# A change to a kernel

A Trainium2 kernel in Tile. Each change is traced through the code before it is run; then its result is given, and at the end why.

## The inputs

From the reference program:

~~~python
D_MODEL = 1024
BATCH = 1
SEQ = 2048
DEPTH = 1
DEC_BATCH = 8
DEC_SEQ = 4
PAST_LEN = 4096
PAGE_SIZE = 128
D_MIX = D_MODEL
N_HEADS_ATT = 8
HEAD_DIM = 64
D_ATT = N_HEADS_ATT * HEAD_DIM
N_GROUPS_SGU = 8
SGU_GROUP_DIM = 64
D_SGU = N_GROUPS_SGU * SGU_GROUP_DIM
CHUNK = 128
BRANCHES = ((128, 1), (512, 4), (2048, 16))
WINDOW = max(w for w, _ in BRANCHES)
Q_BLOCK = 128
N_BUCKETS = 32
MAX_DISTANCE = WINDOW
D_FF = -(-8 * D_MODEL // (3 * 256)) * 256
D_IN = 3 * D_ATT + 2 * D_SGU
EPS = 1e-6
NEG_INF = -1e30
kernel_name = "hymba_dilated_sgu_decoder_step"
_drawn_inputs = setup_inputs
def setup_inputs(seed: int = 0) -> dict:
    key = jax.random.key(seed)
    ks = jax.random.split(key, 20)
    wb = min(WINDOW, PAST_LEN)
    f32 = jnp.float32
    nrm = lambda k, shape: jax.random.normal(k, shape, dtype=f32)
    return {
        "x_prompt": nrm(ks[0], (BATCH, SEQ, D_MODEL)),
        "x_sample": nrm(ks[1], (DEC_BATCH, DEC_SEQ, D_MODEL)),
        "cache_k_win": nrm(ks[2], (DEPTH, DEC_BATCH, wb, N_HEADS_ATT, HEAD_DIM)),
        "cache_v_win": nrm(ks[3], (DEPTH, DEC_BATCH, wb, N_HEADS_ATT, HEAD_DIM)),
        "norm1_g": 1.0 + 0.02 * nrm(ks[4], (DEPTH, D_MODEL)),
        "w_in": nrm(ks[5], (DEPTH, D_MODEL, D_IN)) * D_MODEL ** -0.5,
        "sgu_ln_g": 1.0 + 0.02 * nrm(ks[6], (DEPTH, D_SGU)),
        "sgu_ln_b": 0.02 * nrm(ks[7], (DEPTH, D_SGU)),
        "sgu_w": nrm(ks[8], (DEPTH, N_GROUPS_SGU, CHUNK, CHUNK)) * CHUNK ** -0.5,
        "sgu_b": 1.0 + 0.02 * nrm(ks[9], (DEPTH, N_GROUPS_SGU, CHUNK)),
        "w_out": nrm(ks[10], (DEPTH, D_MIX, D_MODEL)) * D_MIX ** -0.5,
        "norm2_g": 1.0 + 0.02 * nrm(ks[11], (DEPTH, D_MODEL)),
        "w_gate": nrm(ks[12], (DEPTH, D_MODEL, D_FF)) * D_MODEL ** -0.5,
        "w_up": nrm(ks[13], (DEPTH, D_MODEL, D_FF)) * D_MODEL ** -0.5,
        "w_down": nrm(ks[14], (DEPTH, D_FF, D_MODEL)) * D_FF ** -0.5,
        "rel_bias": 0.5 * nrm(ks[15], (N_BUCKETS, N_HEADS_ATT)),
        "final_g": 1.0 + 0.02 * nrm(ks[16], (D_MODEL,)),
    }
def setup_inputs(seed=0):
    import zlib
    import numpy as np
    out = dict(_drawn_inputs(seed))
    spreads = {}
    factors = {'norm1_g': 2.871,
     'sgu_ln_g': 2.743,
     'sgu_ln_b': 2.849,
     'sgu_b': 4.716,
     'norm2_g': 4.571,
     'final_g': 2.854}
    for name, (base, spread) in spreads.items():
        noise = np.random.default_rng([zlib.crc32(name.encode()), seed]).standard_normal(out[name].shape)
        drawn = base * np.exp(spread * noise) if base else spread * noise
        out[name] = jnp.asarray(drawn.astype(out[name].dtype))
    for name, factor in factors.items():
        out[name] = (out[name] * factor).astype(out[name].dtype)
    return out
~~~

## The kernel

This version passes the check below. Parts that the changes do not touch are left out, as marked.

~~~python
import math
from contextlib import ExitStack
import numpy as np
import concourse.bass as bass
import concourse.tile as tile
from concourse import mybir
from concourse._compat import with_exitstack
from concourse.masks import make_identity
F32 = mybir.dt.float32
F32R = mybir.dt.float32r
AF = mybir.ActivationFunctionType
OP = mybir.AluOpType
# ... lines 13 to 16 left out
P = 128
T = 2048
NT = T // P
D = 1024
KD = D // P
H = 8
C = 64
# ... lines 24 to 29 stand in the diff
WB = 2048
EPS = 1e-6
BIG = 3.0e38
SL = 352
RUN = P // NT
def dap(t, offset, pattern):
    return bass.AP(tensor=t.tensor, offset=t.offset + offset, ap=pattern)
class Plan:
    PHASES = ("early", "exp", "low", "scores", "turn", "mid", "values", "out", "misc", "store")
    def __init__(self):
        self.events = []
        self.n = 0
    def at(self, step, phase, fn, *args):
        self.events.append((step, self.PHASES.index(phase), self.n, fn, args))
        self.n += 1
    def run(self, end):
        now = sorted((v for v in self.events if v[0] < end), key=lambda v: v[:3])
        self.events = [v for v in self.events if v[0] >= end]
        for v in now:
            v[3](*v[4])
@with_exitstack
def hymba_step(ctx: ExitStack, tc: tile.TileContext, A: dict, O: dict):
    nc = tc.nc
    sync, act, dve, pool, pe = nc.sync, nc.scalar, nc.vector, nc.gpsimd, nc.tensor
# ... lines 54 to 60 stand in the diff
    pool_ = {}
    ring = [0, 1]
    def ps_s():
        return psum_s.tile([P, 2, 512], F32, name="ps_s", tag="s", bufs=2)
    def bank(which):
        return psum.tile([P, 512], F32, name="ps_%s%d" % ("ttoo"[which], which), tag="b%d" % which, bufs=1)
    def ps_m(which=None):
        if which is None:
            turn[3] = which = (turn[3] + 1) % 4
        return pool_["pm"].tile([P, 512], F32, name="ps_m%d" % which, tag="m%d" % which, bufs=1)
    def ps_o():
        turn[1] ^= 1
        return bank(2 + turn[1])
# ... lines 74 to 83 left out
    cat_d = dram.tile([D + DA, T], F32, name="cat_d")
    f_d = dram.tile([H, 2, T], F32, name="f_d")
    l12_d = dram.tile([H, 768], F32, name="l12_d")
    l3_d = dram.tile([H, 256], F32, name="l3_d")
    b_d = dram.tile([H, P, 768], F32, name="b_d")
# ... lines 89 to 98 stand in the diff
        return consts.tile([P, width], F32, name=tag, tag=tag, bufs=bufs)[:rows]
    def split_sb(hi, lo, src, eng_hi=None, eng_lo=None):
        if eng_hi is None:
            act.activation(hi, src, AF.Copy)
# ... lines 103 to 105 left out
    def newton(r, v):
        dve.reciprocal(r, r)
        if r.shape[-1] == 1:
            dve.tensor_scalar(v, v, r, r, op0=OP.mult, op1=OP.mult)
            dve.tensor_scalar(v, v, -0.5, 1.5, op0=OP.mult, op1=OP.add)
            dve.tensor_scalar(r, r, v, None, op0=OP.mult)
            return
        dve.tensor_mul(v, v, r)
        dve.tensor_mul(v, v, r)
        dve.tensor_scalar(v, v, -0.5, 1.5, op0=OP.mult, op1=OP.add)
        dve.tensor_mul(r, r, v)
# ... lines 117 to 122 left out
    at = plan.at
    ctx.enter_context(tc.manual_schedule(engines={ET.PE, ET.DVE, ET.Activation, ET.Pool, ET.SP}))
    rp = right.enter_context(tc.tile_pool(name="rp", bufs=1, side="right"))
    def zn_tile():
        return rp.tile([P, 512], F32, name="zn", tag="zn", bufs=3)
    def pair_tile(dtype=F32R):
        return rp.tile([P, 2, 512], dtype, name="pair", tag="pair", bufs=2)
    def wide_tile(name):
        return rp.tile([P, 4, 512], F32R, name=name, tag="wide", bufs=2)
    def raw_tile():
        return rp.tile([P, 512], F32, name="raw", tag="raw", bufs=RAW)
    RAW = 3
    xp = left.enter_context(tc.tile_pool(name="xp", bufs=8))
    wp = left.enter_context(tc.tile_pool(name="wp", bufs=8))
# ... lines 137 to 152 left out
    ORDER = ("qkugv", "ugqkv")
    COL = {"q": 0, "k": DA, "v": 2 * DA, "u": 3 * DA, "g": 4 * DA}
    W = {}
    def w_load(n):
        half, ki, k = n // (5 * KD), n // KD % 5, n % KD
        c0 = COL[ORDER[half][ki]]
# ... lines 159 to 162 left out
        wh = wp.tile([P, 512], F32R, name="wh", tag="wh")
# ... lines 164 to 166 left out
        r, k, wh = W.pop((n, "r")), n % KD, W[n][0]
        wl = wp.tile([P, 512], F32R, name="wl", tag="wl")
# ... lines 169 to 174 left out
    xn = {}
# ... lines 176 to 179 left out
        xn[t] = xn["two"][:, z:z + 2]
# ... lines 181 to 183 left out
        act.activation(x, x, AF.Square, accum_out=ss[:, t:t + 1])
# ... lines 185 to 219 left out
        mask["xn"] = quad_tile()[0:2 * SR, 0:2]
# ... lines 221 to 240 left out
        wh, wl = W[(half * 5 + ki) * KD + k]
# ... lines 242 to 255 left out
        act.activation(z, ps, AF.Copy, scale=(rstdn if key == "q" else rstd)[:, t:t + 1])
# ... lines 257 to 294 left out
        act.activation(src, src, AF.Copy, scale=r)
# ... lines 296 to 454 left out
        pp, nm, _ = unit["p", bg]
# ... lines 456 to 458 left out
        pp, _, _ = unit.pop(("p", bg))
# ... lines 460 to 466 left out
        bi = b % 4
# ... lines 468 to 475 left out
        bi = b % 4
        unit["z1"] = z1 = sp.tile([P, 2, ST * H], F32R, name="z1", tag="z1", bufs=1)
        src = pT[:, 2, bi].rearrange("p t h -> p (t h)")
# ... lines 479 to 504 left out
    def sample_out_c(b):
        unit["ao"] = ao = zn_tile()[0:ST]
# ... lines 507 to 513 stand in the diff
            xT[t] = (xp.tile([P, KD, P], F32R, name="xh", tag="xh"), xp.tile([P, KD, P], F32R, name="xl", tag="xl"))
        sync.dma_start(r, A["x_promptT"][z * 512:(z + 1) * 512, t * P:(t + 1) * P].rearrange("(k p) t -> p k t", p=P))
    def x_half_split(t, z):
        ks = slice(z * 4, z * 4 + 4)
# ... lines 518 to 521 left out
    first = [("w", 0), ("x", 0, 0), ("w", 1), ("w", 2), ("w", 3), ("x", 1, 0), ("x", 2, 0), ("w", 4), ("x", 0, 1), ("w", 5), ("x", 1, 1),
# ... lines 523 to 539 left out
    for t, s0, s1 in ((4, -1, 1), (5, -1, 2), (6, 3, 7), (7, 4, 9)):
# ... lines 541 to 670 left out
    ro = right.enter_context(tc.tile_pool(name="ro", bufs=1, side="right", reuse_waits="tile"))
    hev_stack = ExitStack()
    hev = hev_stack.enter_context(tc.tile_pool(name="hev", bufs=1, side="right", reuse_waits="tile"))
    def hsmall(tag, width, bufs, rows=P):
        return ro.tile([P, width], F32, name=tag, tag=tag, bufs=bufs)[:rows]
    def row_tile(name):
        return ro.tile([P, D], F32, name=name, tag="row", bufs=2)
# ... lines 678 to 685 left out
        for nm, w_, parts in (("qh", 0, (0, 0)), ("k", 1, (0, 1)), ("ql", 0, (1, 1))):
# ... lines 687 to 695 left out
            t_ = d["vb"] = value_tile(2 * h + 1)
# ... lines 697 to 699 left out
        t_ = d["vp"] = value_tile(2 * h)
# ... lines 701 to 705 left out
            t_ = d["vb"] = value_tile(2 * h + 1)
# ... lines 707 to 722 left out
        k0 = max(0, n - 4)
# ... lines 724 to 727 left out
        c0 = 512 - n1 * P
# ... lines 729 to 737 left out
        d, st, n, s, c0, w = (it[x] for x in ("d", "st", "n", "s", "c0", "w"))
# ... lines 739 to 751 left out
        hh = grp["ph"][:, slots, :]
# ... lines 753 to 768 left out
        for lo, p, hi in it["lo"]:
# ... lines 770 to 788 left out
        dst = obs[h][:, G * 512:(G + 1) * 512]
# ... lines 790 to 834 left out
        def __init__(self, h, st, eng):
            self.h, self.st, self.eng = h, st["t"], eng
# ... lines 837 to 840 left out
        def b(self):
            self.p = pt = ps_a()
            for z in range(2):
                pe.matmul(pt[:, z * NT:(z + 1) * NT], self.m[:, z].rearrange("p r m -> p (r m)"), sel_n, start=True, stop=True)
# ... lines 845 to 847 left out
        def __init__(self, stats, n0=0, n1=NT):
            self.h, self.t, self.n0, self.n, self.eng = stats.h, stats.st[:, :, n0:n1], n0, n1 - n0, stats.eng
# ... lines 850 to 874 left out
        def turn(self, place=None):
            self.p = pt = (place or ps_a)()
            pe.transpose(pt[0:2 * self.n, 0:P], self.w.rearrange("p a t -> p (a t)"), ident)
        def store(self, place=None):
            n = 2 * self.n
            rows = place()[0:n, 0:P] if place else ap_.tile([2 * NT, P], F32, name="fr", tag="fr", bufs=2)[0:n]
# ... lines 881 to 890 left out
        for z, t_ in enumerate(mf[h, ch]):
            sync.dma_start(t_, dap(f_d, (h * 2 + z) * T + ch * 512, [[0, P], [1, 512]]))
    def merge(h, ch, eng, part=None):
# ... lines 894 to 935 left out
    def load(h):
        next(loads[h])
# ... lines 938 to 978 left out
        for (y, ph), fn in zip(steps, "abc"):
            at(y, ph, lambda fn=fn: getattr(d["s"], fn)())
        return d
    def weights_of(d, steps, n0=0, n1=NT):
        w = {}
        at(*steps[0], lambda: w.update(w=Weights(d["s"], n0, n1)))
        for (y, ph), fn in zip(steps, "weights_a weights_b weights_c weights_d weights_e turn store".split()):
# ... lines 986 to 1049 left out
    lo = low.enter_context(tc.tile_pool(name="lo", bufs=1, reuse_waits="tile"))
    hod = left.enter_context(tc.tile_pool(name="hod", bufs=1, reuse_waits="tile"))
    hv = left.enter_context(tc.tile_pool(name="hv", bufs=1, reuse_waits="tile"))
    ap_ = left.enter_context(tc.tile_pool(name="attn", bufs=2, reuse_waits="tile"))
# ... lines 1054 to 1057 left out
    FC = 2
    TOK = (0, 4, 1, 3, 5, 2, 6)
    def fraw():
        return pool_["fw"].tile([P, 512], F32, name="fr", tag="fr", bufs=8)
    def op_tile():
        t_ = pool_["fg"].tile([P, 2, 512], F32R, name="op", tag="op", bufs=8)
        return t_[:, 0], t_[:, 1]
    def wide_pair(name):
        t_ = rp.tile([P, 2, 1024], F32R, name=name, tag="wide", bufs=2)
        return t_[:, 0], t_[:, 1]
    def ob_pair(name):
        t_ = lo.tile([P, 2, 1024], F32R, name=name, tag="ob", bufs=2)
        return t_[:, 0], t_[:, 1]
    def square_tile():
        return pair_tile(F32).rearrange("p a b -> p (a b)")
    pieces = [(src, dst, b, q) for src, dst in (("cache_k", "ks"), ("cache_v", "vs")) for b in range(SB) for q in range(8)]
    def roll(n):
        for src, dst, b, q in pieces[:n]:
            r0, r1 = q * 256, min((q + 1) * 256, WB - ST)
            sync.dma_start(O[dst][b, r0:r1, :], A[src][b, ST + r0:ST + r1, :])
        del pieces[:n]
    clock = [0]
    due, seq = {}, []
    def later(n, fn, *args, ahead=False):
        due[clock[0] + n, not ahead, len(seq)] = (fn, args)
        seq.append(0)
    def tick():
        clock[0] += 1
        while due and min(due)[0] <= clock[0]:
            fn, args = due.pop(min(due))
            fn(*args)
    class Block:
        def __init__(self, b0, b1):
            self.b0, self.nt = b0, b1 - b0
            self.last = b1 == NT
            self.rows = [P] * self.nt + ([SR] if self.last else [])
            self.w = 64 + (SR // 2 // self.nt if self.last else 0)
            self.acc, self.wo, self.cat, self.late, self.h, self.open, self.s1 = {}, {}, {}, {}, {}, {}, {}
            self.half1, self.xn = {}, {}
        def place(self):
            self.X = []
            for nm in ("xh2", "xl2"):
                t_ = fc.tile([P, 6 * 28 * 64], F32R, name=nm, tag=nm)
                self.X.append(t_[:, 0:self.nt * 28 * self.w].rearrange("p (i n) -> p i n", i=self.nt))
# ... lines 1102 to 1108 stand in the diff
        if B.rows[i] == P:
            t0 = (B.b0 + i) * P
            sync.dma_start(x, A["x_prompt"][t0:t0 + P, :])
# ... lines 1112 to 1119 left out
    def split_wo(B, half, s, place, eng_lo=None):
        B.wo[half, s] = wh, wl = place(s)
# ... lines 1122 to 1129 left out
    def load_cat(B, i, a, b, place=None):
        t0 = (B.b0 + i) * P
# ... lines 1132 to 1135 left out
        for dst, r0, n in ((cl[:, a:b], a * P, b - a), (ch[:, m:b], D + (m - 4) * P, b - m)):
            sync.dma_start(dst.bitcast(F32), cat_d[r0:r0 + n * P, t0:t0 + P].rearrange("(s p) t -> p s t", p=P))
        B.late[i] = (ch, cl)
    def split_cat(B, i, a=0, b=KD, staged=raw_tile):
# ... lines 1140 to 1145 left out
        for y0, y1, src in ((a, min(m, b), cl[:, a:min(m, b)].bitcast(F32)), (m, b, x)):
# ... lines 1147 to 1171 left out
    def rms_b(s1, n, more=None):
        if more is not None:
            dve.tensor_scalar(s1[:n, 0:1], s1[:n, 0:1], more[:n], None, op0=OP.add)
        dve.tensor_scalar(s1[:n, 1:2], s1[:n, 0:1], 1.0 / D, EPS, op0=OP.mult, op1=OP.add)
        act.activation(s1[:n, 2:3], s1[:n, 1:2], AF.Sqrt)
    def rms_c(s1, n):
        v, r = s1[:n, 1:2], s1[:n, 2:3]
        newton(r, v)
        return r
    def norm2_half(B, i, junk=None):
        B.s1[i] = s1 = fl.tile([P, 4], F32, name="s1", tag="s1", bufs=6)
        act.activation(zn_tile() if junk is None else junk, B.acc[i][:, 0:512], AF.Square, accum_out=s1[:, 0:1])
    def norm2_square(B, i, junk):
        n = B.rows[i]
        s1 = B.s1.get(i)
        if s1 is not None:
            act.activation(B.X[0][:, i, 0:512] if junk is None else junk, B.acc[i][:, 512:1024], AF.Square, accum_out=s1[:, 3:4])
# ... lines 1189 to 1202 stand in the diff
            xn = B.xn.pop(i)
            pts = self.pts = []
            for kk in range(2):
                pt = ps_t()
                for k in range(4):
                    c0 = (kk * 4 + k) * P
                    pe.transpose(pt[:, k * P:k * P + n], xn[:n, c0:c0 + P], ident[:n, :n])
                pts.append(pt.rearrange("p (k t) -> p k t", k=4)[:, :, 0:n].rearrange("p k (z t) -> p z k t", z=2))
# ... lines 1211 to 1217 stand in the diff
        def first(self):
            hi, lo_ = self.to
            (b11, b12), (b21, b22) = ((p_[:, 0], p_[:, 1]) for p_ in self.pts)
            (t1, t2), (t3, t4) = ((s_[:, 0], s_[:, 1]) for s_ in self.sums)
            act.activation(t4, b12, AF.Copy)
# ... lines 1223 to 1239 left out
        for z, eng in enumerate((act, dve)):
# ... lines 1241 to 1246 left out
    def norm2_slot(B, k, order):
# ... lines 1248 to 1259 left out
        if cur is not None:
            s1, more = norm2_square(B, cur, zn_tile() if k == n and B.last else None)
        if x:
            x.second()
        if cur is not None:
            rms_b(s1, B.rows[cur], more)
            r = rms_c(s1, B.rows[cur])
        if x:
            x.third()
        if cur is not None:
            norm2_scale(B, cur, r)
# ... lines 1271 to 1304 stand in the diff
            eng.tensor_sub(d[1], d[3], d[0])
        else:
            d[5] = d[1]
            eng.tensor_sub(d[5], d[2], d[1])
    def keep(f, j):
        sync.dma_start(ab_d[f, j], ab[f][j])
# ... lines 1311 to 1347 stand in the diff
    wd = {}
    def split_down(f, eng_lo=None):
        wd[f % FC] = ob_pair("dw")
        split_sb(*wd[f % FC], raws.pop(("d", f)), eng_lo=eng_lo)
    def product(B, u, q):
# ... lines 1353 to 1357 left out
        wh, wl = ops[f, q]
# ... lines 1359 to 1385 left out
        elif q == 4:
            dve.tensor_add(c21, c21, ps)
            dve.tensor_add(c22, c21, u["s1"])
        elif q == 5:
            dve.tensor_add(c12, c12, ps)
# ... lines 1391 to 1397 stand in the diff
            for args in lows:
                if f + 1 < NF:
# ... lines 1400 to 1421 stand in the diff
        cs = slice(half * 512, (half + 1) * 512)
        for z in range(FC):
            dh, dl = wd[z]
            hh, hl, hs_ = h[z]
            if B.rows[i] == P:
                ts = slice(i * P, (i + 1) * P)
                pairs = ((hh[:, ts], dh), (hh[:, ts], dl), (hl[:, ts], dh))
            else:
                pairs = ((hs_, dh), (hs_, dl))
            for y, (l_, r_) in enumerate(pairs):
                pe.matmul(ps[0:nr], l_, r_[:, cs], start=(z == 0 and y == 0),
                          stop=(z == FC - 1 and y == len(pairs) - 1))
        dve.tensor_add(B.acc[i][0:nr, cs], B.acc[i][0:nr, cs], ps[0:nr])
    def down_unit(B, i, h):
        tick()
        for half in range(2):
            down_half(B, i, h, half, ps_o())
    def first_downs(B, i0, i1, h):
        halves = [(i, half, ps) for i in (i0, i1) for half, ps in ((0, ps_o()), (1, ps_m()))]
        for z in range(FC):
            dh, dl = wd[z]
            hh, hl, _ = h[z]
            for y, (i, half, ps) in enumerate(halves):
                if y % 2 == 0 and z:
                    tick()
                cs = slice(half * 512, (half + 1) * 512)
                ts = slice(i * P, (i + 1) * P)
                for x, (l_, r_) in enumerate(((hh[:, ts], dh), (hh[:, ts], dl), (hl[:, ts], dh))):
# ... lines 1450 to 1521 stand in the diff
    gain = []
    U0 = L + 7
    def last_head_free():
        hev_stack.close()
        pool_["fg"] = right.enter_context(tc.tile_pool(name="fg", bufs=8, side="right", reuse_waits="tile"))
# ... lines 1527 to 1554 left out
    plan.run(L + 2)
    pairs.close()
# ... lines 1557 to 1570 stand in the diff
    def half1_split(B, eng_lo, *ss):
        for s in ss:
# ... lines 1573 to 1576 left out
    def sources(B, f, *js):
        for j in js:
            if B.b0 == 0:
                load_quarter(f, j)
            else:
                load_source(f, j)
# ... lines 1583 to 1592 stand in the diff
            open_part(B, i, range(c * 4, c * 4 + 4), c == 0, c == 1)
    def second_phase(B, order, after=None):
        for k, i in enumerate(order):
            norm2_slot(B, k, order)
            B.half1[i] = ps = ps_o()
# ... lines 1598 to 1604 left out
        later(1, norm2_slot, B, len(order), order, ahead=True)
        last = {}
# ... lines 1607 to 1613 left out
    def first_block(B):
# ... lines 1615 to 1627 left out
        def factors():
            for ch in (2, 3):
                merge_load(h, ch)
            half1_load(*range(KD))
        def rest():
# ... lines 1633 to 1639 stand in the diff
        def root_ahead():
            t_ = fl.tile([P, 4], F32, name="s1", tag="s1", bufs=6)
            act.activation(t_[:, 0:1], ident[:, 0:1], AF.Sqrt)
        w = last_half["w"]
        for n, what in ((1, [(w.turn, lambda: ps_t(1)), (w.store, zn_tile)]), (2, [(split_cat, B, 3), (factors,)]),
# ... lines 1645 to 1665 left out
        B.banks = {i: y for y, i in enumerate(order)}
        B.place()
        tiles = [i for i in order if B.rows[i] == P]
# ... lines 1669 to 1679 left out
        for y, fn in enumerate(finals):
# ... lines 1681 to 1686 left out
        for fn in downs:
# ... lines 1688 to 1692 left out
    for bi, B in enumerate(blocks):
# ... lines 1694 to 1698 left out
            hs4 = consts.tile([P, 4, 2 * SR], F32R, name="hs4", tag="cats")
        nb = None if B.last else blocks[bi + 1]
        part = 4 if B.nt == 6 else 2
        units = [dict(f=0, a=0, b=part), dict(f=0, a=part, b=B.nt)] + [dict(f=f, a=0, b=B.nt) for f in range(1, NF)]
        rows = list(range(len(B.rows)))
        last_h = {}
        def one(u, q):
# ... lines 1706 to 1714 left out
            if f + 1 < NF:
                prepare(B, f + 1, q)
            if f + 2 < NF:
# ... lines 1718 to 1758 stand in the diff
    s = a.shape
# ... lines 1760 to 1765 stand in the diff
    large = me + (np.log(df / np.float32(me)) / np.float32(math.log(2048 / me)) * np.float32(16)).astype(np.int32)
    return np.where(dist < me, dist, np.minimum(large, 31))
def _count(d, branches):
    n = np.zeros(d.shape, np.int64)
# ... lines 1770 to 1805 left out
def _arrays(inp):
    f = {k: np.asarray(v) for k, v in inp.items()}
    x = _by_residue(f["x_prompt"].reshape(T, D), 0)
    a = {
# ... lines 1810 to 1815 left out
        "norm1_c": f["norm1_g"].reshape(KD, P).T,
        "w_in": f["w_in"][0],
        "sgu_ln_g": f["sgu_ln_g"],
        "sgu_ln_b": f["sgu_ln_b"],
        "sgu_wT": _by_residue(_by_residue(f["sgu_w"][0].transpose(2, 0, 1), 0), 2),
# ... lines 1821 to 1829 stand in the diff
    }
    a.update(_shape_constants())
    return {k: np.ascontiguousarray(v) for k, v in a.items()}
def kernel(**inputs):
# ... lines 1834 to 1836 left out
    arrays, A, O = {}, {}, {}
    for name, a in _arrays(inputs).items():
        arrays[f"in_{name}_dram"] = a
        A[name] = nc.dram_tensor(f"in_{name}_dram", a.shape, mybir.dt.from_np(a.dtype), kind="ExternalInput").ap()
    for name, shape in _OUT.items():
        O[name] = nc.dram_tensor(f"out_{name}_dram", shape, F32, kind="ExternalOutput").ap()
# ... lines 1843 to 1850 left out
~~~

## The check

Each version is built for the chip and then run in the instruction-level simulator with its race detector on. The run must end, and the outputs must be finite and agree with the reference within bounds. A version can fail by a data race, a semaphore race, a deadlock, NaN or inf, wrong values, a read of memory that it has not written, or a refusal by the build. The simulator fills memory that was never written with NaN and refuses most reads of bytes that still belong to an earlier tile. Tile gives a tile its slot at its first write; tiles of one tag take their slots in the order in which the code first writes them, while other ready work may be reordered; a deadlock over slots is found when the kernel is built.

## Change 1, to the kernel above

~~~diff
--- before.py
+++ after.py
@@ -24,6 +24,7 @@
 DA = 512
 FF = 2816
 NF = FF // P
+NJ = 10
 SB = 8
 ST = 4
 SR = SB * ST
@@ -54,7 +55,7 @@
     consts = ctx.enter_context(tc.tile_pool(name="consts", bufs=1))
     psum = ctx.enter_context(tc.tile_pool(name="psum", bufs=2, space=PSUM))
     dram = ctx.enter_context(tc.tile_pool(name="dram", bufs=1, space=DRAM))
-    left, low, right = ExitStack(), ExitStack(), ExitStack()
+    left, low, right, stay = ExitStack(), ExitStack(), ExitStack(), ExitStack()
     pairs = ExitStack()
     psum_s = pairs.enter_context(tc.tile_pool(name="psum_s", bufs=2, space=PSUM))
     turn = [0, 0, 0, 0]
@@ -89,10 +90,13 @@
     cs_d = dram.tile([SR, D], F32, name="cs_d")
     zs_d = dram.tile([3, SR, DA], F32, name="zs_d")
     ab_d = dram.tile([NF, 7, P, 512], F32, name="ab_d")
+    h_d = dram.tile([2 * NJ, 2, P, T // 2], F32, name="h_d")
+    t_d = dram.tile([NJ, 4, P, 512], F32, name="t_d")
+    x1_d = dram.tile([T, D], F32, name="x1_d")
+    xs1_d = dram.tile([SR, D], F32, name="xs1_d")
     ident = consts.tile([P, P], F32, name="ident")
     make_identity(nc, ident)
     g1c = consts.tile([P, KD], F32, name="g1c")
-    g2c = consts.tile([P, KD], F32, name="g2c")
     rstd = consts.tile([P, NT], F32, name="rstd")
     rstdn = consts.tile([P, NT], F32, name="rstdn")
     def small(tag, width, bufs, rows=P):
@@ -507,7 +511,6 @@
         act.activation(ao, unit["pa"][0:ST, :], AF.Copy)
         sync.dma_start(cs_d[b * ST:(b + 1) * ST, 0:DA], unit["ao"])
     sync.dma_start(g1c, A["norm1_c"])
-    sync.dma_start(g2c, A["norm2_c"])
     def x_half(t, z):
         xT[t, z] = r = sp.tile([P, DA], F32, name="kv", tag="kv", bufs=6).rearrange("p (k t) -> p k t", k=4)
         if z == 0:
@@ -1102,7 +1105,7 @@
             self.ops = [x.rearrange("p i (j k w) -> p i j k w", j=7, k=4) for x in self.X]
     def acc_tile(B, i):
         if i not in B.acc:
-            B.acc[i] = fc.tile([P, D], F32, name="acc%d" % i, tag="acc%d" % i)[0:P if B.rows[i] == P else 2 * SR]
+            B.acc[i] = fa.tile([P, D], F32, name="acc%d" % i, tag="acc%d" % i)[0:P if B.rows[i] == P else 2 * SR]
         return B.acc[i]
     def load_acc(B, i):
         x = acc_tile(B, i)
@@ -1189,14 +1192,14 @@
             return s1, s1[:, 3:4]
         s1 = fl.tile([P, 4], F32, name="s1", tag="s1", bufs=6)
         if n != P:
-            B.xn[i] = fc.tile([P, D], F32, name="xns", tag="acc5")
+            B.xn[i] = fa.tile([P, D], F32, name="xns", tag="acc5")
         act.activation(B.X[0][:, i, 0:D] if n == P else B.xn[i][:n], B.acc[i][:n], AF.Square, accum_out=s1[:n, 0:1])
         return s1, None
     def norm2_scale(B, i, r):
         n = B.rows[i]
         if n == P:
             B.xn[i] = square_tile()
-        act.activation(B.xn[i][:n], B.acc[i][:n], AF.Copy, scale=r)
+        dve.scalar_tensor_tensor(B.xn[i][:n], B.acc[i][:n], r, gain[0][:n], op0=OP.mult, op1=OP.mult)
     class Operands:
         def __init__(self, B, i):
             n = self.n = B.rows[i]
@@ -1211,7 +1214,7 @@
             if n == P:
                 self.to = [x[:, i, :, :, 0:64] for x in B.ops]
             else:
-                t_ = fc.tile([P, D], F32R, name="xst", tag="acc5")
+                t_ = fa.tile([P, D], F32R, name="xst", tag="acc5")
                 B.staged = [t_[:, z * 512:z * 512 + 28 * SR // 2] for z in range(2)]
                 self.to = [x.rearrange("p (j k c) -> p j k c", j=7, k=4) for x in B.staged]
             self.sums = [zn_tile()[:, 0:2 * 4 * (n // 2)].rearrange("p (j k t) -> p j k t", j=2, k=4) for _ in range(2)]
@@ -1271,34 +1274,28 @@
         if x:
             x.last()
     ab, ops = {}, {}
+    QUARTERS = (("w_gate", 0), ("w_up", 0), ("w_up", 1), ("w_gate", 1))
+    RAW_OF = {0: 0, 6: 2, 2: 3}
     def load_source(f, j):
         ab.setdefault(f, {})[j] = w_ = fraw()
-        sync.dma_start(w_, ab_d[f, j])
+        if j in RAW_OF:
+            src, kh = QUARTERS[RAW_OF[j]]
+            sync.dma_start(w_, A[src][f, kh])
+        else:
+            sync.dma_start(w_, ab_d[f, j])
     def load_quarter(f, q):
-        src, k0 = (("w_gate", 0), ("w_up", 0), ("w_up", 4), ("w_gate", 4))[q]
-        ab.setdefault(f, {})["q", q] = w_ = fraw()
-        sync.dma_start(w_.rearrange("p (k c) -> p k c", k=4),
-                       A[src][k0 * P:(k0 + 4) * P, f * P:(f + 1) * P].rearrange("(k p) c -> p k c", p=P))
-    def gained(f, q):
-        w_ = ab[f]["q", q]
-        k0 = (0, 0, 4, 4)[q]
-        if f < 2:
-            w4 = w_.rearrange("p (k c) -> p k c", k=4)
-            pool.tensor_mul(w4, w4, g2c[:, k0:k0 + 4].unsqueeze(2).broadcast_to([P, 4, P]))
-        for k in range(4 * (f > 1)):
-            kk = k + k0
-            act.activation(w_[:, k * P:(k + 1) * P], w_[:, k * P:(k + 1) * P], AF.Copy, scale=g2c[:, kk:kk + 1])
-        j = (0, 3, 6, 2)[q]
-        if j != 3:
-            ab[f][j] = w_
+        src, kh = QUARTERS[q]
+        w_ = fraw()
+        ab.setdefault(f, {})[(0, "q", 6, 2)[q]] = w_
+        sync.dma_start(w_, A[src][f, kh])
     def sums(f, j):
-        d, eng = ab[f], pool if f or j == 5 else dve
+        d, eng = ab[f], dve
         if j == 4:
             d["t"] = (raw_tile(), raw_tile()) if f == 0 else (lambda t_: (t_[:, 0], t_[:, 1]))(pair_tile(F32))
             d[4] = d["t"][0]
-            eng.tensor_sub(d[4], d[0], d["q", 1])
+            eng.tensor_sub(d[4], d[0], d["q"])
         elif j == 3:
-            d[3] = d["q", 1]
+            d[3] = d["q"]
             eng.tensor_add(d[3], d[3], d[6])
         elif j == 1:
             d[1] = d["t"][1]
@@ -1311,37 +1308,25 @@
     def high(f, j):
         ops[f, j] = op_tile()
         act.activation(ops[f, j][0], ab[f][j], AF.Copy)
-    def low_half(f, j):
+    def low_half(f, j, eng=None):
         hi, lo_ = ops[f, j]
-        (pool if f or j else dve).tensor_sub(lo_, ab[f][j], hi.bitcast(F32))
-    def both_halves(f, j):
-        high(f, j)
-        low_half(f, j)
-    FIRST_STAGES = (((gained, 0), (gained, 1)), ((gained, 2), (gained, 3), (sums, 4), (high, 0)),
-                    ((sums, 3), (low_half, 0), (keep, 0), (keep, 6)), ((sums, 1), (keep, 2), (keep, 4)),
-                    ((high, 1), (high, 2), (keep, 3), (keep, 1)), ((low_half, 1), (low_half, 2), (high, 3), (high, 4)),
-                    ((sums, 5), (low_half, 3), (low_half, 4), (high, 5)), ((high, 6), (low_half, 5), (keep, 5)), ((low_half, 6),))
-    ODD_STAGES = (((sums, 4), (sums, 3), (keep, 0)), ((sums, 1), (both_halves, 0), (keep, 6), (keep, 2)), ((both_halves, 1), (keep, 4)),
-                  ((both_halves, 2), (keep, 3)), ((both_halves, 3), (keep, 1)), ((sums, 5), (both_halves, 4)), ((both_halves, 5),),
-                  ((both_halves, 6), (keep, 5)), ())
-    EVEN_STAGES = ((), ((both_halves, 0), (keep, 3)), ((both_halves, 1), (keep, 1)), ((both_halves, 2),), ((both_halves, 3),),
-                   ((sums, 5), (both_halves, 4)), ((both_halves, 5),), ((both_halves, 6), (keep, 5)), ())
-    ODD_AHEAD = {5: ((gained, 0), (gained, 1)), 6: ((gained, 2), (gained, 3))}
-    EVEN_AHEAD = {3: ((gained, 0), (gained, 1)), 4: ((gained, 2), (gained, 3), (keep, 0)), 5: ((sums, 4), (sums, 3), (keep, 6)),
-                  6: ((sums, 1), (keep, 2), (keep, 4))}
+        (eng or pool).tensor_sub(lo_, ab[f][j], hi.bitcast(F32))
+    STAGES = (((sums, 4), (sums, 3), (high, 0)), ((sums, 1), (keep, 4), (keep, 1), (low_half, 0), (high, 1)), ((low_half, 1), (high, 2), (keep, 3)),
+              ((low_half, 2), (high, 3)), ((low_half, 3), (high, 4), (sums, 5)), ((low_half, 4), (high, 5), (keep, 5)),
+              ((low_half, 5), (high, 6)), ((low_half, 6),), ())
     def prepare(B, f, s):
         if B.b0 == 0:
-            for fn, j in (ODD_STAGES if f % 2 else EVEN_STAGES if f else FIRST_STAGES)[s]:
+            for fn, j in STAGES[s]:
                 fn(f, j)
             return
         for fn, j in ((low_half, s - 1), (high, s)):
             if 0 <= j < 7:
-                fn(f, j)
+                if fn is low_half and B.last and j in (1, 4):
+                    fn(f, j, dve)
+                else:
+                    fn(f, j)
         if s < 7 and f + 1 < NF:
             load_source(f + 1, s)
-    def ahead_of(f, s):
-        for fn, j in (ODD_AHEAD if f % 2 else EVEN_AHEAD).get(s, ()):
-            fn(f, j)
     def load_down(f):
         raws["d", f] = w_ = pool_["fd"]
         sync.dma_start(w_, A["w_down"][f * P:(f + 1) * P, :])
@@ -1391,7 +1376,8 @@
             u["g", 1] = silu_of(u, 1, c12)
         elif q == 6:
             if a == 0:
-                B.h[f % FC] = wide_pair("hw") + (hs4[:, f // FC % 2 * FC + f % FC] if B.last else None,)
+                w_ = (rp.tile([P, 2, 1024], F32, name="hr", tag="wide", bufs=2)[:, :, 0:B.nt * 64], None) if f < 2 * NJ else wide_pair("hw")
+                B.h[f % FC] = w_ + (hs4[:, f // FC % 2 * FC + f % FC] if B.last else None,)
             lows = hidden(B, u, 1, c22)
             dve.tensor_add(c21, c21, ps)
             lows += hidden(B, u, 0, c21)
@@ -1400,22 +1386,34 @@
                     later(1, dve.tensor_sub, *args)
                 else:
                     dve.tensor_sub(*args)
+            if f < 2 * NJ and b == B.nt:
+                c0 = B.b0 * 64
+                sync.dma_start(h_d[f].rearrange("q p t -> p q t")[:, :, c0:c0 + B.nt * 64], B.h[f % FC][0])
     def silu_of(u, z, c):
         g = bank(z)[:, 0:c.shape[-1]] if u["n"] else c
         act.activation(g, c, AF.Silu)
         return g
     def hidden(B, u, zz, c):
         f, a, b, g = u["f"], u["a"], u["b"], u["g", zz]
-        dve.tensor_mul(g, g, c)
         hh, hl, hs_ = B.h[f % FC]
-        g = g.rearrange("p (i w) -> p i w", w=B.w)
-        hi, lo_ = (v[:, a * P:b * P].rearrange("p (i z c) -> p i z c", z=2, c=64)[:, :, zz] for v in (hh, hl))
-        act.activation(hi, g[:, :, 0:64], AF.Copy)
-        lows = [(lo_, g[:, :, 0:64], hi.bitcast(F32))]
+        lows = []
+        if f < 2 * NJ:
+            g4, c4 = (v.rearrange("p (m q w) -> p m q w", q=2, w=B.w) for v in (g, c))
+            dst = hh.rearrange("p q (m z t) -> p m q z t", z=2, t=64)[:, a // 2:b // 2, :, zz]
+            dve.tensor_mul(dst, g4[:, :, :, 0:64], c4[:, :, :, 0:64])
+            g3, c3 = (v.rearrange("p (i w) -> p i w", w=B.w) for v in (g, c))
+            if B.last:
+                dve.tensor_mul(g3[:, :, 64:], g3[:, :, 64:], c3[:, :, 64:])
+        else:
+            dve.tensor_mul(g, g, c)
+            g3 = g.rearrange("p (i w) -> p i w", w=B.w)
+            hi, lo_ = (v[:, a * P:b * P].rearrange("p (i z c) -> p i z c", z=2, c=64)[:, :, zz] for v in (hh, hl))
+            act.activation(hi, g3[:, :, 0:64], AF.Copy)
+            lows = [(lo_, g3[:, :, 0:64], hi.bitcast(F32))]
         if B.last:
             hi, lo_ = (hs_[:, v * SR:(v + 1) * SR].rearrange("p (z i c) -> p z i c", z=2, i=B.nt)[:, zz, a:b] for v in range(2))
-            act.activation(hi, g[:, :, 64:], AF.Copy)
-            lows.append((lo_, g[:, :, 64:], hi.bitcast(F32)))
+            act.activation(hi, g3[:, :, 64:], AF.Copy)
+            lows.append((lo_, g3[:, :, 64:], hi.bitcast(F32)))
         return lows
     def down_half(B, i, h, half, ps):
         nr = P if B.rows[i] == P else 2 * SR
@@ -1450,72 +1448,207 @@
                     pe.matmul(ps, l_, r_[:, cs], start=(z == 0 and x == 0), stop=(z == FC - 1 and x == 2))
                 if z:
                     dve.tensor_add(B.acc[i][:, cs], B.acc[i][:, cs], ps)
-    def final_a(B, i, then=None):
-        n = B.rows[i]
-        y = square_tile()
-        if n == SR:
-            act.activation(y[0:SR], B.acc[i][SR:2 * SR], AF.Copy)
-            dve.tensor_add(B.acc[i][0:SR], B.acc[i][0:SR], y[0:SR])
+    def x1_store(B, i, nb):
+        t0 = (B.b0 + i) * P
+        sync.dma_start(x1_d[t0:t0 + P, :], B.acc[i])
+        if nb and i < len(nb.rows):
+            later(3, load_acc, nb, i)
+    def final_a(x, out):
+        n = x.shape[0]
         s1 = fl.tile([P, 4], F32, name="s1", tag="s1", bufs=6)
-        act.activation(y[:n], B.acc[i][:n], AF.Square, accum_out=s1[:n, 0:1])
+        act.activation(square_tile()[:n], x, AF.Square, accum_out=s1[:n, 0:1])
         later(1, rms_b, s1, n)
-        later(2, final_b, B, i, s1, then)
-    def final_b(B, i, s1, then):
-        n = B.rows[i]
-        x = B.acc[i][:n]
+        later(2, final_b, x, out, s1)
+    def final_b(x, out, s1):
+        n = x.shape[0]
         r = rms_c(s1, n)
-        dve.scalar_tensor_tensor(x, x, r, gain[0][:n], op0=OP.mult, op1=OP.mult)
-        later(1, final_store, B, i, then)
-    def final_store(B, i, then):
-        if B.rows[i] == P:
-            t0 = (B.b0 + i) * P
-            sync.dma_start(O["yp"][t0:t0 + P, :], B.acc[i])
-        else:
-            sync.dma_start(O["ys"], B.acc[i][0:SR])
-        if then:
-            later(1, *then)
-    def last_rows(B, h):
-        sa, va, ra, sb, vb, rb_ = (fl.tile([P, 4], F32, name="s1", tag="s1", bufs=6) for _ in range(6))
-        def squares(i, s_, c):
-            n = B.rows[i]
-            act.activation(square_tile()[:n], B.acc[i][:n], AF.Square, accum_out=s_[:n, c:c + 1])
-        def roots(s_, v, r, a, b):
-            dve.tensor_scalar(v[:, a:b], s_[:, a:b], 1.0 / D, EPS, op0=OP.mult, op1=OP.add)
-            act.activation(r[:, a:b], v[:, a:b], AF.Sqrt)
-        def scaled_row(i, r):
-            n = B.rows[i]
-            x = B.acc[i][:n]
-            dve.scalar_tensor_tensor(x, x, r[:n], gain[0][:n], op0=OP.mult, op1=OP.mult)
-            final_store(B, i, None)
+        dve.scalar_tensor_tensor(x, x, r, gain[1][:n], op0=OP.mult, op1=OP.mult)
+        later(1, sync.dma_start, out, x)
+    EVICTS = ((0, 0), (0, 0), (0, 1), (1, 1), (1, 1), (0, 1), (1, 0))
+    NS = 7 * NJ
+    TAIL = 3
+    class Down:
+        def __init__(self, p2):
+            self.p2 = p2
+            self.a, self.w, self.src, self.ops, self.acc, self.sq = {}, {}, {}, {}, {}, {}
+        def at(self, n):
+            return n // NS, n % NS // NJ, n % NJ
+        def fr(self):
+            return self.p2.tile([P, 512], F32, name="fr2", tag="fr2", bufs=10)
+        def b(self, j, y, z, place=None):
+            t_ = (place or self.fr)()
+            f = 2 * j + y
+            sync.dma_start(t_, A["w_down"][f * P:(f + 1) * P, z * 512:(z + 1) * 512])
+            return t_
+        def t(self, j, i):
+            t_ = self.fr()
+            sync.dma_start(t_, t_d[j, i])
+            return t_
+        def load(self, n):
+            if n >= 2 * NS:
+                return
+            hv, s, j = self.at(n)
+            for key, y, q in (((("a11", 0, 0),), (("a21", 0, 1), ("a12", 1, 0)), (("a22", 1, 1),)) + ((),) * 4)[s]:
+                self.a[key, j] = t_ = self.p2.tile([P, 512], F32, name=key, tag=key, bufs=NJ)
+                sync.dma_start(t_, h_d[2 * j + y, q, :, hv * 512:(hv + 1) * 512])
+            if hv == 0 and s == 0:
+                w = [self.b(j, 0, 0), self.b(j, 0, 1), self.b(j, 1, 1, raw_tile)]
+            elif hv == 0 and s == 2:
+                w = [self.t(j, 2), self.b(j, 0, 0)]
+            elif hv == 0 and s == 6:
+                w = [self.b(j, 1, 0), self.t(j, 1)]
+            else:
+                w = [(lambda: self.b(j, 0, 0), lambda: self.b(j, 1, 0), lambda: self.t(j, 1), lambda: self.t(j, 0),
+                      lambda: self.t(j, 2), lambda: self.b(j, 1, 1), lambda: self.t(j, 3))[s]()]
+            self.w[n] = w
+        def sums(self, n):
+            if n >= 2 * NS:
+                return
+            hv, s, j = self.at(n)
+            a11, a12, a21, a22 = (self.a.get((key, j)) for key in ("a11", "a12", "a21", "a22"))
+            w = self.w[n]
+            if hv == 0 and s == 0:
+                dve.tensor_sub(w[2], w[2], w[1])
+                dve.tensor_sub(w[1], w[1], w[0])
+                sync.dma_start(t_d[j, 2], w[2])
+                sync.dma_start(t_d[j, 0], w[1])
+            elif hv == 0 and s == 2:
+                pool.tensor_add(w[0], w[0], w[1])
+                sync.dma_start(t_d[j, 1], w[0])
+            elif hv == 0 and s == 6:
+                dve.tensor_sub(w[0], w[0], w[1])
+                sync.dma_start(t_d[j, 3], w[0])
+            self.src[n] = (a11, a12, None, a11, a21, a12, a22)[s]
+            if s == 1:
+                dve.tensor_sub(a21, a11, a21)
+            elif s == 2:
+                self.src[n] = x = zn_tile()
+                dve.tensor_sub(x, a22, a21)
+                dve.tensor_add(a11, a11, x)
+            elif s == 4:
+                dve.tensor_add(a12, a12, a21)
+            elif s == 5:
+                dve.tensor_sub(a12, a12, a22)
+        def split(self, n):
+            if n >= 2 * NS:
+                return
+            self.ops[n] = (hh, hl), (wh, wl) = op_tile(), op_tile()
+            h, w = self.src.pop(n), self.w.pop(n)[0]
+            act.activation(wh, w, AF.Copy)
+            act.activation(hh, h, AF.Copy)
+            pool.tensor_sub(wl, w, wh.bitcast(F32))
+            dve.tensor_sub(hl, h, hh.bitcast(F32))
+        def mats(self, n, ms=range(4)):
+            hv, s, j = self.at(n)
+            if j == 0 and 0 in ms:
+                if s == 0:
+                    self.Y = [ps_m(x) for x in range(4)]
+                elif s in (1, 3):
+                    self.Z = [bank(x) for x in range(4)]
+            banks = self.Z if s in (1, 3, 5) else self.Y
+            first = j == 0 and s in (0, 1, 3)
+            (hh, hl), (wh, wl) = self.ops[n]
+            for m in ms:
+                ts = slice(m * P, (m + 1) * P)
+                pe.matmul(banks[m], hh[:, ts], wh, start=first, stop=False)
+                pe.matmul(banks[m], hh[:, ts], wl, start=False, stop=False)
+                pe.matmul(banks[m], hl[:, ts], wh, start=False, stop=j == NJ - 1)
+            self.banks = banks
+        def acc_loads(self, hv, q, y):
+            x = (wide_pair if q == 0 else ob_pair)("ac")
+            for z in range(2):
+                i = hv * 8 + (2 * y + z) * 2 + q
+                self.acc[i] = x[z].bitcast(F32)
+                sync.dma_start(self.acc[i], x1_d[i * P:(i + 1) * P, :])
+        def evict(self, hv, s, m, banks):
+            q, c = EVICTS[s]
+            cs = slice(c * 512, (c + 1) * 512)
+            x = self.acc[hv * 8 + 2 * m + q][:, cs]
+            dve.tensor_add(x, x, banks[m])
+        def final(self, i):
+            final_a(self.acc[i], O["yp"][i * P:(i + 1) * P, :])
+        def run(self, start):
+            for n in range(2 * NS - TAIL):
+                hv, s, j = self.at(n)
+                tick()
+                self.load(n + 6)
+                if hv == 0 and s == 0 and j in (2, 4, 6, 8):
+                    self.acc_loads(0, (j - 2) // 4, j // 2 % 2 == 0)
+                if hv == 1 and s == 0 and j in (4, 5):
+                    self.acc_loads(1, 0, j - 4)
+                if hv == 1 and s == 1 and j in (4, 5):
+                    self.acc_loads(1, 1, j - 4)
+                if n % 3 == 0:
+                    roll(1)
+                if n >= start:
+                    self.sums(n + 3)
+                    self.split(n + 3)
+                self.mats(n)
+                if n >= NJ and j < 4:
+                    phv, ps_, _ = self.at(n - j - 1)
+                    self.evict(phv, ps_, j, self.prev)
+                    if ps_ == 5:
+                        self.final(phv * 8 + 2 * j)
+                    if ps_ == 6:
+                        self.final(phv * 8 + 2 * j + 1)
+                    if hv == 1 and s == 5:
+                        self.square_half(j)
+                if j == NJ - 1:
+                    self.prev = self.banks
+            self.tail()
+        def square_half(self, m):
+            x = self.acc[8 + 2 * m + 1][:, 512:]
+            self.sq[m] = s1 = self.p2.tile([P, 4], F32, name="sq", tag="sq", bufs=4)
+            act.activation(zn_tile(), x, AF.Square, accum_out=s1[:, 3:4])
+            pool.tensor_mul(x, x, gain[1][:, 512:])
+        def tail(self):
+            n0 = 2 * NS - TAIL
+            for _ in range(4):
+                tick()
+            for m in range(4):
+                for n in range(n0, 2 * NS):
+                    self.mats(n, (m,))
+                self.evict(1, 6, m, self.Y)
+                i = 8 + 2 * m + 1
+                x, s1 = self.acc[i], self.sq[m]
+                act.activation(zn_tile(), x[:, 0:512], AF.Square, accum_out=s1[:, 0:1])
+                rms_b(s1, P, s1[:, 3:4])
+                r = rms_c(s1, P)
+                dve.scalar_tensor_tensor(x[:, 0:512], x[:, 0:512], r, gain[1][:, 0:512], op0=OP.mult, op1=OP.mult)
+                act.activation(x[:, 512:], x[:, 512:], AF.Copy, scale=r)
+                for z in range(2):
+                    sync.dma_start(O["yp"][i * P:(i + 1) * P, z * 512:(z + 1) * 512], x[:, z * 512:(z + 1) * 512])
+    def second_part(B, h):
         m = len(B.rows) - 1
-        act.activation(ra[:, 3:4], ident[:, 0:1], AF.Sqrt)
-        dve.memset(sb, 1.0)
+        left.close()
+        gain.append(row_tile("final_g"))
+        d = Down(left.enter_context(tc.tile_pool(name="p2", bufs=1, reuse_waits="tile")))
+        for n in range(3):
+            d.load(n)
         first_downs(B, 0, 1, h)
-        squares(0, sa, 0)
-        squares(1, sa, 1)
+        d.load(3)
+        d.sums(0)
+        d.split(0)
         down_unit(B, m, h)
-        roots(sa, va, ra, 0, 2)
-        tick()
-        y = square_tile()
-        act.activation(y[0:SR], B.acc[m][SR:2 * SR], AF.Copy)
-        pool.tensor_add(B.acc[m][0:SR], B.acc[m][0:SR], y[0:SR])
-        newton(ra[:, 0:2], va[:, 0:2])
-        down_half(B, 2, h, 0, ps_o())
-        scaled_row(0, ra[:, 0:1])
-        down_half(B, 2, h, 1, ps_o())
-        squares(2, sb, 0)
-        squares(m, sb, 1)
-        scaled_row(1, ra[:, 1:2])
-        down_half(B, 3, h, 0, ps_m())
-        roots(sb, vb, rb_, 0, 2)
-        newton(rb_[:, 0:2], vb[:, 0:2])
-        down_half(B, 3, h, 1, ps_m())
-        squares(3, sb, 2)
-        scaled_row(2, rb_[:, 0:1])
-        roots(sb, vb, rb_, 2, 3)
-        newton(rb_[:, 2:3], vb[:, 2:3])
-        scaled_row(3, rb_[:, 2:3])
-        scaled_row(m, rb_[:, 1:2])
+        d.load(4)
+        d.sums(1)
+        d.split(1)
+        down_unit(B, 2, h)
+        d.load(5)
+        d.sums(2)
+        d.split(2)
+        down_unit(B, 3, h)
+        sync.dma_start(gain[1], dap(A["final_g"], 0, [[0, P], [1, D]]))
+        for i in range(m):
+            later(1 + i, x1_store, B, i, None)
+        def sample_final():
+            y = square_tile()
+            x = B.acc[m]
+            act.activation(y[0:SR], x[SR:2 * SR], AF.Copy)
+            dve.tensor_add(x[0:SR], x[0:SR], y[0:SR])
+            final_a(x[0:SR], O["ys"])
+        later(8, sample_final)
+        d.run(0)
     blocks = [Block(0, 6), Block(6, 12), Block(12, NT)]
     B = blocks[0]
     B.banks = (2, 0, 3, 4, 5, 2)
@@ -1557,14 +1690,15 @@
     pool_["pm"] = ctx.enter_context(tc.tile_pool(name="psum_m", bufs=1, space=PSUM, reuse_waits="tile"))
     plan.run(U0)
     left.close()
+    fa = stay.enter_context(tc.tile_pool(name="fa", bufs=1, reuse_waits="tile"))
     fc = left.enter_context(tc.tile_pool(name="fc", bufs=1, reuse_waits="tile"))
     pool_["fw"] = left.enter_context(tc.tile_pool(name="fw", bufs=1, reuse_waits="tile"))
     fl = right.enter_context(tc.tile_pool(name="fl", bufs=1, side="right", reuse_waits="tile"))
     h = H - 1
-    gain.append(row_tile("final_g"))
+    gain.append(row_tile("norm2_g"))
     pool_["fd"] = row_tile("fd")
     def acc_place(i):
-        return tuple(fc.tile([P, D], F32R, name="accm", tag="acc%d" % (i + z)).rearrange("p (s t) -> p s t", t=P) for z in range(2))
+        return tuple(fa.tile([P, D], F32R, name="accm", tag="acc%d" % (i + z)).rearrange("p (s t) -> p s t", t=P) for z in range(2))
     def both(*what):
         for fn, *args in what:
             fn(*args)
@@ -1583,10 +1717,8 @@
     def first_operands(B):
         for y in range(9):
             later(1 + y, prepare, B, 0, y)
-        if B.b0 == 0:
-            for y in (5, 6):
-                later(5 + y, ahead_of, 1, y)
-        later(6, load_down, 0)
+        if B.last:
+            later(6, load_down, 0)
     def open_unit(B, i):
         for c in range(2):
             tick()
@@ -1633,7 +1765,7 @@
             for ch in (2, 3):
                 merge(h, ch, pool)
                 merge_store(h, ch, ch + 1)
-            sync.dma_start(gain[0], dap(A["final_g"], 0, [[0, P], [1, D]]))
+            sync.dma_start(gain[0], dap(A["norm2_r"], 0, [[0, P], [1, D]]))
         def first_half(i):
             open_end(B, i)
             norm2_half(B, i, B.X[0][:, i, 0:512])
@@ -1718,41 +1850,39 @@
                 if bi == 0 and f:
                     if q in (0, 2):
                         sources(B, f + 2, q, q + 1)
-                if bi == 0:
-                    ahead_of(f + 2, q)
             elif nb:
                 for s in {(0, 2): (0, 1), (0, 4): (2, 3), (1, 3): (4, 5), (1, 5): (6, 7)}.get((f + 2 - NF, q), ()):
                     load_wo(0, s, fraw)
                 if f + 1 == NF and q > 0:
                     split_wo(nb, 0, q - 1, lambda s: op_tile())
-            if f + 1 < NF and q in (1, 3, 5)[:(1, 3, 3 if f < 2 else 2)[bi]]:
+            if f + 1 < NF and q in (1, 4)[:(1, 2, 0)[bi]]:
                 roll(1)
-            if f % 2 == 0 and q == 6:
-                split_down(f, dve if bi == 0 and f == 0 else None)
+            down = B.last or f >= 2 * NJ
+            if down and f % 2 == 0 and q == 6:
+                split_down(f, dve if B.last else None)
                 load_down(f + 1)
             elif f % 2 == 1 and q == 3:
-                split_down(f)
-                if f + 1 < NF:
+                if down:
+                    split_down(f, dve if B.last else None)
+                if f + 1 < NF and (B.last or f + 1 == 2 * NJ):
                     load_down(f + 1)
-        def downs_of(pair, a, b):
-            for i in rows[a:b]:
-                down_unit(B, i, pair)
         for n, u in enumerate(units):
             u["n"] = n
             for q in range(7):
                 one(u, q)
-                if u["f"] % 2 == 0 and u["f"] > 0 and 3 <= q < 6:
-                    downs_of((B.h[0], B.h[1]), *((0, 2), (2, 4), (4, 9))[q - 3])
+                if B.last and u["f"] % 2 == 0 and u["f"] > 0 and q == 4:
+                    down_unit(B, len(rows) - 1, (B.h[0], B.h[1]))
         pair = (B.h[0], B.h[1])
         if B.last:
-            last_rows(B, pair)
+            second_part(B, pair)
         else:
             last = ([4] if nb.last else []) + [i for i in rows if not (nb.last and i == 4)]
             downs = [lambda B=B, pair=pair: first_downs(B, last[0], last[1], pair)]
             downs += [lambda B=B, pair=pair, i=i: down_unit(B, i, pair) for i in last[2:]]
-            finals = [lambda B=B, nb=nb, i=i: final_a(B, i, (load_acc, nb, i) if i < len(nb.rows) else None) for i in last]
+            finals = [lambda B=B, nb=nb, i=i: x1_store(B, i, nb) for i in last]
     roll(len(pieces))
     left.close()
+    stay.close()
     low.close()
     right.close()
 def _by_residue(a, axis, back=False):
@@ -1760,6 +1890,9 @@
     two = (NT, RUN) if back else (RUN, NT)
     a = a.reshape(s[:axis] + (s[axis] // P,) + two + s[axis + 1:])
     return np.ascontiguousarray(np.swapaxes(a, axis + 1, axis + 2)).reshape(s)
+def _by_slice(w):
+    w = w.reshape(2, KD // 2, P, NF, P).transpose(3, 0, 2, 1, 4)
+    return np.ascontiguousarray(w).reshape(NF, 2, P, KD // 2 * P)
 def _bucket(dist):
     me = 16
     df = np.maximum(dist, 1).astype(np.float32)
@@ -1821,9 +1954,9 @@
         "sgu_wsT": f["sgu_w"][0][:, :ST, :ST].transpose(2, 0, 1),
         "sgu_bT": _by_residue(f["sgu_b"][0].T, 0),
         "w_out": f["w_out"][0],
-        "norm2_c": f["norm2_g"].reshape(KD, P).T,
-        "w_gate": f["w_gate"][0],
-        "w_up": f["w_up"][0],
+        "norm2_r": f["norm2_g"].reshape(1, D),
+        "w_gate": _by_slice(f["w_gate"][0]),
+        "w_up": _by_slice(f["w_up"][0]),
         "w_down": f["w_down"][0],
         "rel_bias": f["rel_bias"],
         "final_g": f["final_g"].reshape(1, D),
~~~

### Trace

1. The diff, hunk by hunk.
 - `NJ = 10`, the `stay` stack, and DRAM tiles `h_d`, `t_d`, `x1_d`, `xs1_d`; `g2c` and its load go.
 - `acc`, `xns` and `xst` move from `fc` to the new pool `fa`.
 - `norm2_scale` multiplies by `gain[0]` on the Vector engine.
 - Gate/up quarters load presliced by `_by_slice`; `gained` and the ahead stages go; `STAGES` replaces three tables.
 - For `f < 20`, `hidden` writes fp32 products into a "wide" tile and `h_d`.
 - `final_store` and `last_rows` become `x1_store`, `Down` and `second_part`, using tags a11 to a22, fr2, raw, op, wide, ob and banks m0-m3, b0-b3.
 - The main loop restricts down projections to the last block or `f >= 20`; the host arrays change.

2. Norm gain. Does something fill `gain[0]` before its first read? `sync.dma_start(gain[0], dap(A["norm2_r"], ...))` stands in `rest()`, and `norm2_scale` reads it through a tracked tile. The array is [1, D], read with partition step 0. The placement of `rest` relative to the first `norm2_scale` is in left-out lines, but the old final gain load needed no such early place, so this is not fully decidable. Scaling the columns before the transpose is the same mathematics as scaling weight rows.

3. Weight slices. `_by_slice` gives (f, half, p, k, c), so row (half*4+k)*128+p becomes [f, half, p, k*128+c], the old quarter layout. For quarter q the key is `(0, "q", 6, 2)[q]`. `RAW_OF` sends 0 to `w_gate` 0, 6 to `w_up` 1, 2 to `w_gate` 1, matching. `STAGES` keeps 4, 1, 3, 5, exactly the `ab_d` entries still reread. Closed.

4. `h_d` layout. Block 0, unit a=0, b=4: `g4` has m=2, q=2, w=64; `dst` covers m 0:2. Second unit 4:6 covers m 2:3. Tile i lands in plane i%2, column (i//2)*128. Block offsets are `b0*64` = 0, 384, 768, and the last block writes 256 columns to 1024. `Down` reads `hv*512` and slice m, tile hv*8+2m+q. The mapping agrees.

5. Product algebra. At s=1 a21 becomes A11-A21; at s=2 x = A22-A11+A21 and a11 becomes A21+A22; at s=4,5 a12 becomes A12+A11-A21-A22. Stored T entries are t0=B12-B11, t2=B22-B12, t1=t2+B11, t3=B21-t1. C11 receives P1 and P2. C12 receives P1+P6, then P5+P3. C22 receives P5, then P1+P6+P7. C21 receives P1+P6+P7 plus A22·t3, whose sign is already reversed. This is a valid seven-product scheme with matching `EVICTS`.

6. Scratch and row slots. `row_tile("final_g")` is a third "row" tile over two buffers. It is first written after the last norm2 multiply, and `fd` stays in its own slot. The `acc_loads` for hv=1 come at j=4,5, after the evictions and finals of the old tiles have begun. No cycle appears there.

7. The raw slots in the prologue. Tag "raw" has `bufs=RAW`, with `RAW = 3` printed. `load(0)`, `load(1)`, `load(2)` each call `self.b(j, 1, 1, raw_tile)`: three slots. Then `d.load(3)` comes before `d.sums(0)`. Does the fourth raw write have a slot? The first raw tile is used by `dve.tensor_sub(w[2], ...)` and `sync.dma_start(t_d[j, 2], w[2])` in `sums(0)`. That store is on SP behind the fourth load. `tc.manual_schedule(engines={ET.PE, ET.DVE, ET.Activation, ET.Pool, ET.SP})` names SP among the engines scheduled by hand. If SP keeps written order, the load waits for a release needing a store behind it. A later rebinding of `RAW` would be in left-out lines; the printed value gives a cycle.

8. Bank reuse inside one half. Y is evicted for s=0 during s=1, while PE fills Z. Z of s=1 is evicted during s=2, before `self.Z = [bank(x) ...]` at s=3. Z of s=3 is evicted during s=4, then accumulated at s=5. Those alternate without a circular wait.

9. Bank reuse between halves. At n=69 s=6 ends with `self.prev` = Y, tiles m0-m3. At n=70, hv=1, s=0, `mats` makes `self.Y = [ps_m(x) for x in range(4)]`, each tag `bufs=1`. Its matmul on m1 needs the old m1 tile released. The reader is `self.evict(phv, ps_, j, self.prev)` with j=1, at n=71. What stands ahead of that eviction on the Vector engine? At n=71 `self.split(74)` comes first.

10. Operand slots at that point. `op_tile` has `bufs=8`, and each `split` takes two. Before `mats(70)` the pairs for 70, 71, 72, 73 hold 8 slots. `split(74)` must reuse the slots of 70, which release only after all matmuls of `mats(70)`. So `dve.tensor_sub(hl, h, hh.bitcast(F32))` of 74 waits for `mats(70)`; `mats(70)` waits at m1 for the eviction at n=71; that eviction stands behind the subtraction in the Vector stream. The Trainium skill calls the Vector queue strict FIFO and says matmuls start and complete in program order, so nothing on the chip breaks this. Only a build-time reordering could, and these engines are under the manual schedule.

11. Tail. The final three products are issued bank by bank with operands for 137 to 139 held in 6 slots, and each bank is evicted after its own stop. `rms_b(s1, P, s1[:, 3:4])` adds the pre-gain square of the right half, computed before `pool.tensor_mul`. All operands are SBUF for Pool. Sound.

12. Weighing. Values and layouts trace correctly. Two circular waits remain: the raw ring at `d.load(3)`, met first, and the m banks with the op ring at n=70. Both rest on written order being kept on the manually scheduled engines; the second needs no hidden constant. The forecast is a deadlock over slots found at the build, with residual doubt about how much the scheduler may reorder.

Verdict before the run: it deadlocks (chance of passing: 30 in 100).

### Result

The version deadlocked.

~~~text
DeadlockException: Deadlock detected!
Tile raw_22515 (needed by I-22516, InstDMACopy from kernel.py::1481) is waiting for a slot of tag 'raw' (without tag= or offset=, a tile's tag is its name) of pool 'rp' (bufs=3); all of that tag's slots are held by raw_22459, raw_22467, raw_22475.
If the tiles on a line above must be live at the same time, raise bufs= for their tag or give some of them another tag.
  line 1976, in kernel: with tile.TileContext(nc) as tc:
~~~

## Why change 1 failed

Another version passed the same check. Against the failing version (the hunks that bear on the fault; one other is left out):

~~~diff
--- before.py
+++ after.py
@@ -1542,17 +1542,17 @@
             hv, s, j = self.at(n)
             if j == 0 and 0 in ms:
                 if s == 0:
-                    self.Y = [ps_m(x) for x in range(4)]
+                    self.Y = [(bank if hv else ps_m)(x) for x in range(4)]
                 elif s in (1, 3):
-                    self.Z = [bank(x) for x in range(4)]
+                    self.Z = [(ps_m if hv else bank)(x) for x in range(4)]
             banks = self.Z if s in (1, 3, 5) else self.Y
-            first = j == 0 and s in (0, 1, 3)
+            first, more = j == 0 and s in (0, 1, 3), s in (2, 4, 5, 6)
             (hh, hl), (wh, wl) = self.ops[n]
             for m in ms:
                 ts = slice(m * P, (m + 1) * P)
-                pe.matmul(banks[m], hh[:, ts], wh, start=first, stop=False)
-                pe.matmul(banks[m], hh[:, ts], wl, start=False, stop=False)
-                pe.matmul(banks[m], hl[:, ts], wh, start=False, stop=j == NJ - 1)
+                pe.matmul(banks[m], hh[:, ts], wh, start=first, stop=False, skip_group_check=more)
+                pe.matmul(banks[m], hh[:, ts], wl, start=False, stop=False, skip_group_check=more)
+                pe.matmul(banks[m], hl[:, ts], wh, start=False, stop=j == NJ - 1, skip_group_check=more)
             self.banks = banks
         def acc_loads(self, hv, q, y):
             x = (wide_pair if q == 0 else ob_pair)("ac")
@@ -1567,10 +1567,12 @@
             dve.tensor_add(x, x, banks[m])
         def final(self, i):
             final_a(self.acc[i], O["yp"][i * P:(i + 1) * P, :])
-        def run(self, start):
+        def run(self):
             for n in range(2 * NS - TAIL):
                 hv, s, j = self.at(n)
                 tick()
+                self.sums(n + 3)
+                self.split(n + 3)
                 self.load(n + 6)
                 if hv == 0 and s == 0 and j in (2, 4, 6, 8):
                     self.acc_loads(0, (j - 2) // 4, j // 2 % 2 == 0)
@@ -1580,9 +1582,6 @@
                     self.acc_loads(1, 1, j - 4)
                 if n % 3 == 0:
                     roll(1)
-                if n >= start:
-                    self.sums(n + 3)
-                    self.split(n + 3)
                 self.mats(n)
                 if n >= NJ and j < 4:
                     phv, ps_, _ = self.at(n - j - 1)
@@ -1626,17 +1625,17 @@
         for n in range(3):
             d.load(n)
         first_downs(B, 0, 1, h)
-        d.load(3)
         d.sums(0)
         d.split(0)
+        d.load(3)
         down_unit(B, m, h)
-        d.load(4)
         d.sums(1)
         d.split(1)
+        d.load(4)
         down_unit(B, 2, h)
-        d.load(5)
         d.sums(2)
         d.split(2)
+        d.load(5)
         down_unit(B, 3, h)
         sync.dma_start(gain[1], dap(A["final_g"], 0, [[0, P], [1, D]]))
         for i in range(m):
~~~

The fault is written order against the "raw" ring. In the prologue `d.load(0)` to `d.load(2)` each take a raw slot through `self.b(j, 1, 1, raw_tile)`, filling all three (`RAW = 3`, and `bufs=3` in the message). `d.load(3)` then writes a fourth raw tile before `d.sums(0)`. The first tile's last reader is `sync.dma_start(t_d[j, 2], w[2])` in that `sums(0)`. This store stands behind the fourth load on SP, which is in `tc.manual_schedule(...)`. The load waits for the store, and the store stands behind the load. The message names a DMA copy at kernel.py line 1481 waiting for 'raw' with three holders. Counted from the hunk header, line 1481 is the `sync.dma_start(t_, A["w_down"]...)` of `Down.b`, and the three holders' numbers are 8 apart, which fits one raw tile in each of the first three loads. The waiting copy is therefore that of the fourth load.

The rule comes from the code's manual schedule together with the message. The repair puts `d.sums(0)`, `d.sums(1)` and `d.sums(2)` before `d.load(3)`, `d.load(4)` and `d.load(5)`. In `run` it puts `self.sums(n + 3)` before `self.load(n + 6)`, where n = 0 would have met the same ring again with tiles 3, 4 and 5 held. That removes the cycle; it does not silence a check. The bank swap on `hv` and `skip_group_check` are separate changes.

On a chip. The build stops while the instructions are being ordered, so no program exists and nothing reaches a chip.

The trace in hindsight. The forecast was right, and step 7 decided it. The message settles step 7's open doubt: the ring is still `bufs=3`, with no larger rebinding in left-out lines. It also shows that the scheduler did not move the load behind the store. Steps 9 and 10 recount correctly (four pairs in 8 op slots, eviction of m1 at n=71 behind `split(74)`), but that cycle is not run. The passing version does not have it, because with `hv` set Y takes `bank` and Z takes `ps_m`. Step 2 rested on left-out lines. The trace did not examine `start=False` matmuls after an earlier `stop`, for which the repair adds `skip_group_check=more`; whether the check objects is not run.

To carry over. When loads are issued ahead on a manually ordered queue, count the ring's slots up to the first reuse, and check that the operation that frees the oldest slot is not written later on that same queue.
